# Weight streaming through a bf16 DRAM scratch with HWDGE reloads, plus rescheduled x loads and one conv tap moved to ScalarE

A Trainium2 kernel in raw Bass for eight cores, reviewed for correctness before it was run.

## The reference

~~~python
import jax, jax.numpy as jnp
from jax import lax
import numpy as np
D_MODEL = 1024
BATCH = 16
SEQ = 2048
DEPTH = 1
D_FF = 2816
N_HEADS = 8
QK_NOPE_DIM = 64
QK_ROPE_DIM = 32
QK_HEAD_DIM = QK_NOPE_DIM + QK_ROPE_DIM
V_HEAD_DIM = 64
Q_LORA_RANK = 384
KV_LORA_RANK = 256
CONV_DIM = 1024
CONV_WIDTH = 3
ROPE_THETA = 10000.0
Q_BLOCK = 128
NORM_EPS = 1e-6
ATTN_OUT_DIM = N_HEADS * V_HEAD_DIM
N_BRANCHES = 2
IN_SIZES = (Q_LORA_RANK, KV_LORA_RANK, QK_ROPE_DIM, CONV_DIM, CONV_DIM, CONV_DIM, D_MODEL, D_MODEL)
IN_DIM = sum(IN_SIZES)
IN_SPLITS = tuple(int(s) for s in np.cumsum(IN_SIZES)[:-1])
kernel_name = "hybrid_mla_shortconv_macaron_block"
def rmsnorm(x, gain):
    x32 = x.astype(jnp.float32)
    y = x32 * lax.rsqrt(jnp.mean(x32 * x32, axis=-1, keepdims=True) + NORM_EPS)
    return (y * gain.astype(jnp.float32)).astype(x.dtype)
def swiglu(h, w_gate, w_up, w_down):
    return (jax.nn.silu(h @ w_gate) * (h @ w_up)) @ w_down
def rope(t, positions):
    half = QK_ROPE_DIM // 2
    inv_freq = 1.0 / (ROPE_THETA ** (jnp.arange(half, dtype=jnp.float32) / half))
    ang = positions.astype(jnp.float32)[..., None] * inv_freq
    ang = ang.reshape(ang.shape[:2] + (1,) * (t.ndim - 3) + (half,))
    cos, sin = jnp.cos(ang).astype(t.dtype), jnp.sin(ang).astype(t.dtype)
    t1, t2 = t[..., :half], t[..., half:]
    return jnp.concatenate([t1 * cos - t2 * sin, t1 * sin + t2 * cos], axis=-1)
def causal_block_attention(q, k, v):
    b, s, h, dq = q.shape
    nb = s // Q_BLOCK
    scale = QK_HEAD_DIM ** -0.5
    q_blocks = q.reshape(b, nb, Q_BLOCK, h, dq).transpose(1, 0, 2, 3, 4)
    key_pos = jnp.arange(s)
    def one_block(args):
        qb, blk = args
        scores = jnp.einsum('bqhd,bkhd->bhqk', qb, k).astype(jnp.float32) * scale
        q_pos = blk * Q_BLOCK + jnp.arange(Q_BLOCK)
        mask = key_pos[None, :] <= q_pos[:, None]
        scores = jnp.where(mask[None, None], scores, -1e30)
        p = jax.nn.softmax(scores, axis=-1).astype(v.dtype)
        return jnp.einsum('bhqk,bkhd->bqhd', p, v)
    out = lax.map(one_block, (q_blocks, jnp.arange(nb)))
    return out.transpose(1, 0, 2, 3, 4).reshape(b, s, h * V_HEAD_DIM)
def setup_inputs(seed: int = 0) -> dict:
    key = jax.random.key(seed)
    ks = jax.random.split(key, 32)
    def w(k, shape, fan_in):
        return jax.random.normal(k, shape, jnp.float32) * fan_in ** -0.5
    def gain(k, n):
        return 1.0 + 0.02 * jax.random.normal(k, (n,), jnp.float32)
    positions = jnp.broadcast_to(jnp.arange(SEQ, dtype=jnp.int32)[None, :], (BATCH, SEQ))
    return {
        "x": jax.random.normal(ks[0], (BATCH, SEQ, D_MODEL), jnp.float32),
        "positions": positions,
        "ffn1_norm": gain(ks[1], D_MODEL),
        "ffn1_w_gate": w(ks[2], (D_MODEL, D_FF), D_MODEL),
        "ffn1_w_up": w(ks[3], (D_MODEL, D_FF), D_MODEL),
        "ffn1_w_down": w(ks[4], (D_FF, D_MODEL), D_FF),
        "mix_norm": gain(ks[5], D_MODEL),
        "w_in": w(ks[6], (D_MODEL, IN_DIM), D_MODEL),
        "gate_bias": 0.01 * jax.random.normal(ks[7], (N_BRANCHES * D_MODEL,), jnp.float32),
        "q_a_norm": gain(ks[8], Q_LORA_RANK),
        "w_uq": w(ks[9], (Q_LORA_RANK, N_HEADS * QK_HEAD_DIM), Q_LORA_RANK),
        "kv_a_norm": gain(ks[10], KV_LORA_RANK),
        "w_uk": w(ks[11], (KV_LORA_RANK, N_HEADS * QK_NOPE_DIM), KV_LORA_RANK),
        "w_uv": w(ks[12], (KV_LORA_RANK, N_HEADS * V_HEAD_DIM), KV_LORA_RANK),
        "q_head_norm": gain(ks[13], QK_HEAD_DIM),
        "k_head_norm": gain(ks[14], QK_HEAD_DIM),
        "w_proj_attn": w(ks[15], (ATTN_OUT_DIM, D_MODEL), ATTN_OUT_DIM),
        "conv_w": w(ks[16], (CONV_WIDTH, CONV_DIM), CONV_WIDTH),
        "w_proj_conv": w(ks[17], (CONV_DIM, D_MODEL), CONV_DIM),
        "w_out": w(ks[18], (D_MODEL, D_MODEL), D_MODEL),
        "ffn2_norm": gain(ks[19], D_MODEL),
        "ffn2_w_gate": w(ks[20], (D_MODEL, D_FF), D_MODEL),
        "ffn2_w_up": w(ks[21], (D_MODEL, D_FF), D_MODEL),
        "ffn2_w_down": w(ks[22], (D_FF, D_MODEL), D_FF),
    }
def reference(x, positions, ffn1_norm, ffn1_w_gate, ffn1_w_up, ffn1_w_down,
              mix_norm, w_in, gate_bias, q_a_norm, w_uq, kv_a_norm, w_uk, w_uv,
              q_head_norm, k_head_norm, w_proj_attn, conv_w, w_proj_conv, w_out,
              ffn2_norm, ffn2_w_gate, ffn2_w_up, ffn2_w_down):
    b, s, _ = x.shape
    for _layer in range(DEPTH):
        x = x + 0.5 * swiglu(rmsnorm(x, ffn1_norm), ffn1_w_gate, ffn1_w_up, ffn1_w_down)
        h = rmsnorm(x, mix_norm)
        proj = h @ w_in
        q_lat, kv_lat, k_rope_raw, xc, gB, gC, gate_logits = jnp.split(proj, IN_SPLITS, axis=-1)[:7] + []  if False else jnp.split(proj, IN_SPLITS, axis=-1)[:7]
        gate_logits = proj[..., IN_SPLITS[-1]:] if False else jnp.concatenate([gate_logits, proj[..., IN_SPLITS[-1]:]], axis=-1)
        q = (rmsnorm(q_lat, q_a_norm) @ w_uq).reshape(b, s, N_HEADS, QK_HEAD_DIM)
        c_kv = rmsnorm(kv_lat, kv_a_norm)
        k_nope = (c_kv @ w_uk).reshape(b, s, N_HEADS, QK_NOPE_DIM)
        v = (c_kv @ w_uv).reshape(b, s, N_HEADS, V_HEAD_DIM)
        k_rope = jnp.broadcast_to(k_rope_raw[:, :, None, :], (b, s, N_HEADS, QK_ROPE_DIM))
        k = jnp.concatenate([k_nope, k_rope], axis=-1)
        q = rmsnorm(q, q_head_norm)
        k = rmsnorm(k, k_head_norm)
        q = jnp.concatenate([q[..., :QK_NOPE_DIM], rope(q[..., QK_NOPE_DIM:], positions)], axis=-1)
        k = jnp.concatenate([k[..., :QK_NOPE_DIM], rope(k[..., QK_NOPE_DIM:], positions)], axis=-1)
        y_a = causal_block_attention(q, k, v) @ w_proj_attn
        u = gC * xc
        up = jnp.pad(u, ((0, 0), (CONV_WIDTH - 1, 0), (0, 0)))
        z = conv_w[0] * up[:, :s] + conv_w[1] * up[:, 1:s + 1] + conv_w[2] * up[:, 2:s + 2]
        y_b = (gB * z) @ w_proj_conv
        gates = jax.nn.sigmoid(gate_logits + gate_bias)
        merged = gates[..., :D_MODEL] * y_a + gates[..., D_MODEL:] * y_b
        x = x + merged @ w_out
        x = x + 0.5 * swiglu(rmsnorm(x, ffn2_norm), ffn2_w_gate, ffn2_w_up, ffn2_w_down)
    return x
~~~

## The kernel before

This version passed the check below.

Parts that the change does not touch are left out, as marked.

~~~python
import math
import numpy as np
import concourse.bass as bass
import concourse.mybir as mybir
from concourse.bass_utils import run_bass_kernel_spmd
F32 = mybir.dt.float32
BF16 = mybir.dt.bfloat16
I32 = mybir.dt.int32
AF = mybir.ActivationFunctionType
ALU = mybir.AluOpType
AX = mybir.AxisListType
NCORES = 8
S = 2048
D = 1024
DFF = 2816
NH = 8
DQK = 96
QL = 384
KVL = 256
TOK = 4096
G = 512
TPG = G // 128
NG = TOK // G
GPS = S // G
NTILE = TOK // 128
NFC = DFF // 128
EPS = 1e-6
NSLOT = 4
SLOTF = 5632
SM_SHIFT = math.sqrt(96.0)
KR = [(0, 4), (4, 11), (11, 22)]
NDELAY = 2
P_G1, P_GM, P_G2 = 0, 8, 16
P_GQ, P_GKV = 24, 27
P_GQH, P_GKH = 29, 125
P_GB = 221
P_CW = 237
P_INVF = 261
P_ID = 277
P_TRI = 405
P_GQC = 533
P_GKC = 534
NPAR = 535
# ... lines 44 to 57 left out
class FW:
# ... lines 59 to 68 left out
    def new_sem(self, name):
        self.sems[name] = self.nc.alloc_semaphore(name)
        return name
    def new_dma_sem(self, name):
        k = self.new_sem("d_" + name)
        self.dma_vals[k] = 0
# ... lines 75 to 119 left out
    def op(self, engname, fn, reads=(), writes=(), signal=True):
# ... lines 121 to 141 left out
        return ev
    def dma(self, issuer, semk, fns, reads=(), writes=()):
        eng = self.E[issuer]
        reads = self._flat(reads)
# ... lines 146 to 160 left out
    def wait(self, engname, reads):
        eng = self.E[engname]
        self._emit_waits(eng, self._collect(eng, self._flat(reads), ()))
    def final_wait(self, engname, semks):
        eng = self.E[engname]
        for semk in semks:
# ... lines 167 to 192 left out
FFN_GU = 2 * 8 * 128
FFN_D = NFC * 128
RING = 14336
UQKV = 3 * 768 + 2 * 1024
NWS = 16
def piece_sizes():
# ... lines 199 to 212 left out
    return sz
def stage_order(ng):
    st = [("f1", 0)]
    if ng > 1:
# ... lines 217 to 223 left out
def pack_weights(inp):
    f32 = np.float32
    def kt(w):
        K, N = w.shape
# ... lines 228 to 288 left out
def build_program(ng=NG, order=None):
    recording = order is None
    order = [] if recording else order
    nc = bass.Bass("TRN2", target_bir_lowering=False)
    sizes = piece_sizes()
    offs = {}
    o = 0
    for n, F in sizes.items():
        offs[n] = o
        o += F
    WTOT = o
    x_d = nc.dram_tensor("x", [NG, 128, 8, G], F32, kind="ExternalInput").ap()
    pos_d = nc.dram_tensor("pos", [128, NTILE], I32, kind="ExternalInput").ap()
    par_d = nc.dram_tensor("par", [128, NPAR], F32, kind="ExternalInput").ap()
    ws_d = nc.dram_tensor("ws", [128, WTOT], F32, kind="ExternalInput").ap()
    out_d = nc.dram_tensor("out", [NG, 128, 8, G], F32, kind="ExternalOutput").ap()
    fw = FW(nc)
    sb = nc.alloc_sbuf_tensor
    op = fw.op
    par = sb("par_sb", [128, NPAR], F32)
    d_parg = Dep("parg")
    d_par = [Dep("par"), d_parg]
    pos_t = sb("pos_sb", [128, NTILE], I32)
    d_pos = Dep("pos")
    identb = sb("identb", [128, 128], BF16)
    d_id = Dep("id")
    trib = sb("trib", [128, 128], BF16)
    d_tri = Dep("tri")
    sinT = sb("sinT", [128, NTILE, 16], F32)
    cosT = sb("cosT", [128, NTILE, 16], F32)
    d_sin, d_cos = Dep("sin"), Dep("cos")
# ... lines 320 to 326 left out
    d_x = [[Dep(f"x{i}_{c}") for c in range(8)] for i in range(2)]
    hTb = [sb(f"hT{i}", [128, 8, G], BF16) for i in range(2)]
    d_hTb = [[Dep(f"hT{i}_{c}") for c in range(8)] for i in range(2)]
    actT = sb("actT", [128, NFC, G], BF16)
    d_act = [Dep(f"act{c}") for c in range(NFC)]
    KT = sb("KT", [128, NH, S], BF16)
    d_KT = [Dep(f"KT{t}") for t in range(S // 128)]
    Vc = sb("Vc", [128, S // 128, NH, 65], BF16)
    d_V = [Dep(f"V{t}") for t in range(S // 128)]
    QT = sb("QT", [128, NH, G], BF16)
    d_QT = [Dep(f"QT{t}") for t in range(TPG)]
    attn_tok = sb("attn_tok", [128, TPG, 512], BF16)
    d_atok = [Dep(f"atok{t}") for t in range(TPG)]
    attnT = sb("attnT", [128, 4, G], BF16)
    d_attnT = [Dep(f"attnT{t}") for t in range(TPG)]
    convT = sb("convT", [128, 8, G], BF16)
    d_conv = [Dep(f"conv{c}") for c in range(8)]
    mrgT = QT
    d_mrg = [Dep(f"mrg{c}") for c in range(8)]
    carry = sb("carry", [128, 8, 2], F32)
    d_carry = [Dep(f"carry{c}") for c in range(8)]
    ring = sb("ring", [128, RING], BF16)
    s_w = [fw.new_dma_sem(f"w{i}") for i in range(NWS)]
    uqkv = sb("uqkv", [128, UQKV], BF16)
    d_uqkv = Dep("uqkv")
    wqv = uqkv[:, 0:2304].rearrange("p (k n) -> p k n", k=3)
    wkv = uqkv[:, 2304:4352].rearrange("p (k n) -> p k n", k=2)
    sqb = [sb(f"sq{i}", [128, G], F32) for i in range(2)]
    d_sq = [Dep(f"sq{i}") for i in range(2)]
    onesB = sb("onesB", [128, 128], BF16)
    d_onesB = Dep("onesB")
    accs = [sb(f"acc{i}", [128, G], F32) for i in range(2)]
    d_accs = [Dep(f"acc{i}") for i in range(2)]
    sqv = [t[:].bitcast(BF16) for t in sqb]
    acc3 = [sqv[0][:, 0:512], sqv[0][:, 512:1024], sqv[1][:, 0:512]]
    d_acc3 = [d_sq[0], d_sq[0], d_sq[1]]
    rbc = sb("rbc", [128, G], F32)
    d_rbc = Dep("rbc")
    rbcv = rbc[:].bitcast(BF16)
# ... lines 366 to 387 left out
    def act_view(c0, nch, dtype, n):
        ap = actT[:, c0:c0 + nch, :].rearrange("p a b -> p (a b)")
        if dtype == F32:
            ap = ap.bitcast(F32)
        return ap[:, 0:n], [d_act[c] for c in range(c0, c0 + nch)]
    conv_f = convT[:].rearrange("p a b -> p (a b)")
    SQ = conv_f[:, 0:3072].bitcast(F32).rearrange("p (h d) -> p h d", h=16)
# ... lines 395 to 407 left out
    for i in range(4):
        a_, d_ = act_view(18 + i, 1, BF16, 512)
        pt.append(a_)
        d_pt.append(d_)
    rec = sb("rec", [128, 4], F32)
# ... lines 413 to 415 left out
    d_xcs = [units[0][1], units[1][1]]
    zb = [units[2][0], units[3][0]]
    d_zb = [units[2][1], units[3][1]]
    ubv = [act_view(8 + 3 * i, 3, F32, 514) for i in range(2)]
    ub = [u[0] for u in ubv]
    d_ub = [u[1] for u in ubv]
    sa = [units[0][0], units[1][0]]
    d_sa = [units[0][1], units[1][1]]
# ... lines 424 to 438 left out
    pools = {}
    banks = [nc.alloc_psum_tensor(f"bank{i}", [128, 512], F32) for i in range(8)]
    d_bank = [Dep(f"bank{i}", excl=True) for i in range(8)]
    ALLB = tuple(range(8))
    def psum(pool=ALLB):
        i = pools.get(pool, 0)
        pools[pool] = i + 1
        i = pool[i % len(pool)]
        return banks[i], d_bank[i]
    def bview(bank):
        return bank[:].bitcast(BF16).rearrange("p (a b) -> p a b", a=8)
    s_set = fw.new_dma_sem("set")
    s_uq = fw.new_dma_sem("uq")
    s_xin = [[fw.new_dma_sem(f"xin{i}_{c}") for c in range(8)] for i in range(2)]
    s_xout = [[fw.new_dma_sem(f"xout{i}_{c}") for c in range(8)] for i in range(2)]
    ws = {"next": 0, "use": 0, "head": 0, "live": [], "old": [], "held": []}
    wdep = {}
    def w_fill(limit=None):
        while ws["next"] < (len(order) if limit is None else limit):
            i = ws["next"]
            F = sizes[order[i]]
            off = ws["head"]
            if off + F > RING:
                off = 0
            for (a, b, j) in ws["live"]:
                if a < off + F and off < b:
                    return
            if i >= NWS and any(j <= i - NWS for (_, _, j) in ws["live"]):
                return
            kill = [e for e in ws["old"] if e[0] < off + F and off < e[1]]
            ws["old"] = [e for e in ws["old"] if not (e[0] < off + F and off < e[1])]
            extra = [wdep[j] for (_, _, j) in kill]
            if i >= NWS:
                extra.append(wdep[i - NWS])
            d = Dep(f"wp{i}")
            wdep[i] = d
            wo_ = offs[order[i]]
            fw.dma("pool", s_w[i % NWS],
                   [lambda e, off=off, wo_=wo_, F=F: e.dma_start(out=ring[:, off:off + F], in_=ws_d[:, wo_:wo_ + F])],
                   writes=[d] + extra)
            ws["live"].append((off, off + F, i))
            ws["next"] += 1
            ws["head"] = off + F
    def w_release(i):
        for e in ws["live"]:
            if e[2] == i:
                ws["live"].remove(e)
                ws["old"].append(e)
                return
    def w_get(name, keep=()):
        if recording:
            order.append(name)
            return ring[:, 0:sizes[name]], Dep("none")
        i = ws["use"]
        ws["use"] += 1
        assert order[i] == name, (order[i], name)
        for (hn, hi) in list(ws["held"]):
            if hn not in keep:
                w_release(hi)
                ws["held"].remove((hn, hi))
        w_fill()
        assert i in wdep, ("weight piece not issued", name)
        ws["held"].append((name, i))
        off = [e[0] for e in ws["live"] if e[2] == i][0]
        return ring[:, off:off + sizes[name]], wdep[i]
    def rsqrt_small(dst, d_dst, src, d_src, n, mul):
        ra = n_ra[:, 0:n]
        op("act", lambda e: e.activation(out=ra, in_=src, func=AF.Ln, scale=mul, bias=epsT[:]),
           reads=[d_src, d_epsT], writes=[d_nra])
        op("act", lambda e: e.activation(out=dst, in_=ra, func=AF.Exp, scale=-0.5), reads=[d_nra], writes=[d_dst])
    def norm_sq(xb, c, ai=0):
        dst, d_dst = (accs[ai], d_accs[ai]) if c == 0 else (sqb[c % 2], d_sq[c % 2])
        op("act", lambda e: e.activation(out=dst[:], in_=xres[xb][:, c, :], func=AF.Square),
           reads=[d_x[xb][c]], writes=[d_dst])
    def norm_add(c, ai=0):
        acc, d_acc = accs[ai], d_accs[ai]
        b = c % 2
        op("dve", lambda e: e.tensor_tensor(out=acc[:], in0=acc[:], in1=sqb[b][:], op=ALU.add),
           reads=[d_acc, d_sq[b]], writes=[d_acc])
    def norm_stat(xb, c, ai=0):
        norm_sq(xb, c, ai)
        if c > 0:
            norm_add(c, ai)
    def gain_only(xb, hb, gcol, c, eng, d_g):
        g_ = par[:, gcol + c:gcol + c + 1]
        if eng == "act":
            op("act", lambda e: e.activation(out=hTb[hb][:, c, :], in_=xres[xb][:, c, :], func=AF.Copy, scale=g_),
               reads=[d_x[xb][c], d_g], writes=[d_hTb[hb][c]])
        else:
            op("dve", lambda e: e.tensor_scalar(out=hTb[hb][:, c, :], in0=xres[xb][:, c, :], scalar1=g_, scalar2=None, op0=ALU.mult),
               reads=[d_x[xb][c], d_g], writes=[d_hTb[hb][c]])
    def ln_table():
        op("act", lambda e: e.activation(out=n_ra[:, 0:1], in_=epsT[:], func=AF.Ln), reads=[d_epsT], writes=[d_nra])
    def rms_of(pb, dpb):
        op("act", lambda e: e.activation(out=rbc[:], in_=pb[:], func=AF.Ln, bias=epsT[:]),
           reads=[dpb, d_epsT], writes=[d_rbc])
        op("act", lambda e: e.activation(out=rbc[:], in_=rbc[:], func=AF.Exp, scale=-0.5),
           reads=[d_rbc], writes=[d_rbc])
    def norm_direct(pb, dpb):
# ... lines 538 to 541 left out
        rms_of(pb, dpb)
    def norm_finish(pool):
        pb, dpb = psum(pool)
        for i in range(3):
            op("pe", lambda e, i=i: e.matmul(pb[:], lhsT=onesB[:], rhs=acc3[i], start=(i == 0), stop=(i == 2)),
               reads=[d_onesB, d_acc3[i]], writes=[dpb], signal=(i == 2))
        rms_of(pb, dpb)
    def norm_split(ai=0, parts=None):
        acc, d_acc = accs[ai], d_accs[ai]
        p3, d3 = (acc3, d_acc3) if parts is None else parts
        op("dve", lambda e: e.tensor_copy(out=p3[0], in_=acc[:]), reads=[d_acc], writes=[d3[0]])
        op("dve", lambda e: e.tensor_tensor(out=acc[:], in0=acc[:], in1=p3[0], op=ALU.subtract),
           reads=[d_acc, d3[0]], writes=[d_acc])
        op("dve", lambda e: e.tensor_copy(out=p3[1], in_=acc[:]), reads=[d_acc], writes=[d3[1]])
        op("dve", lambda e: e.tensor_tensor(out=p3[2], in0=acc[:], in1=p3[1], op=ALU.subtract),
           reads=[d_acc, d3[1]], writes=[d3[2]])
    if ng > 1:
        hTb.append(KT[:, :, S - G:S])
        d_hTb.append([[Dep(f"hT2_{c}"), d_KT[12:16]] for c in range(8)])
    hN = KT[:, :, S // 2:S // 2 + G]
    d_hN = [Dep(f"hN{c}") for c in range(8)]
    d_KTn = d_KT[8:12]
    def norm_apply(xb, hb, gcol, c):
        dst, d_dst = (hN, [d_hN[c]] + (d_KTn if c == 0 else [])) if hb is None else (hTb[hb], [d_hTb[hb][c]])
        op("dve", lambda e: e.scalar_tensor_tensor(out=dst[:, c, :], in0=xres[xb][:, c, :],
                                                    scalar=par[:, gcol + c:gcol + c + 1], in1=rbc[:],
                                                    op0=ALU.mult, op1=ALU.mult),
           reads=[d_x[xb][c], d_rbc, d_par], writes=d_dst)
    FB, AB = (0, 1, 2, 3), (4, 5, 6, 7)
    def ffn(xb, hb, f, sched, stats_after=False, tail_store=None, cold=None):
        hT, d_hT = hTb[hb], d_hTb[hb]
        def gu_mm(parts, ks, h_, d_h, last=()):
# ... lines 574 to 655 left out
    def latents(hb, g):
# ... lines 657 to 659 left out
        ST = {}
# ... lines 661 to 748 left out
        def t_q(tt):
# ... lines 750 to 760 left out
            op("dve", lambda e: e.tensor_tensor(out=qr_t[:], in0=qr_t[:],
                                                 in1=par[:, None, P_GQH + 64:P_GQH + 96].broadcast_to([128, NH, 32]), op=ALU.mult),
               reads=[d_qr, d_par], writes=[d_qr])
            cosb = cosT[:, gt_, None, :].broadcast_to([128, NH, 16])
            sinb = sinT[:, gt_, None, :].broadcast_to([128, NH, 16])
# ... lines 766 to 780 left out
        def t_tr(tt):
            st = gi * TPG + tt
            tsl = slice(tt * 128, (tt + 1) * 128)
            tq, d_tq = psum(AB)
# ... lines 785 to 792 left out
            op("dve", lambda e: e.tensor_scalar(out=QT[0:96, :, tsl], in0=tqv[0:96, :, :],
                                                 scalar1=par[0:96, P_GQC:P_GQC + 1], scalar2=None, op0=ALU.mult),
               reads=[d_tq, d_par], writes=[d_QT[tt]])
            op("act", lambda e: e.activation(out=KT[0:96, :, st * 128:(st + 1) * 128], in_=tkv[0:96, :, :], func=AF.Copy,
                                              scale=par[0:96, P_GKC:P_GKC + 1]),
               reads=[d_tk, d_par], writes=[d_KT[st]])
        return lat_pe, lat_stat, kr_pe, lat_fin, t_mm, t_stat, t_q, t_k, t_tr
    def latent_sched(xb, hb, g, norm):
        lat_pe, lat_stat, kr_pe, lat_fin, t_mm, t_stat, t_q, t_k, t_tr = latents(hb, g)
        L = lambda f, *a: (lambda: f(*a))
        sc = {4: [L(lat_pe, 0), L(lat_pe, 1)],
# ... lines 804 to 807 left out
        if norm:
            sc[0] = [L(norm_split, 1)]
            sc[1] = [L(norm_finish, (4, 5))]
            sc[2] = [L(norm_apply, xb, hb, P_GM, c) for c in range(5)]
            sc[3] = [L(norm_apply, xb, hb, P_GM, c) for c in range(5, 8)]
        for tt in range(TPG):
            s0 = 9 + 5 * tt
            for i, f in ((0, t_mm), (1, t_stat), (2, t_q), (3, t_k)):
                sc.setdefault(s0 + i, []).append(L(f, tt))
            sc.setdefault(s0 + 5, []).append(L(t_tr, tt))
        return sc
    def rope(dst1, dst2, t1, t2, cosb, sinb, tmp, d_tmp, reads, writes, eng="dve"):
        a, b_, c_, d_ = tmp
        da, db, dc, dd = d_tmp
        op(eng, lambda e: e.tensor_tensor(out=a, in0=t1, in1=cosb, op=ALU.mult), reads=reads, writes=[da])
        op(eng, lambda e: e.tensor_tensor(out=b_, in0=t2, in1=sinb, op=ALU.mult), reads=reads, writes=[db])
        op(eng, lambda e: e.tensor_tensor(out=c_, in0=t1, in1=sinb, op=ALU.mult), reads=reads, writes=[dc])
        op(eng, lambda e: e.tensor_tensor(out=d_, in0=t2, in1=cosb, op=ALU.mult), reads=reads, writes=[dd])
        op(eng, lambda e: e.tensor_tensor(out=dst1, in0=a, in1=b_, op=ALU.subtract), reads=[da, db], writes=writes)
        op(eng, lambda e: e.tensor_tensor(out=dst2, in0=c_, in1=d_, op=ALU.add), reads=[dc, dd], writes=writes)
    SB_, OB_, CB_ = (0, 1, 2), (3, 4), (5, 6, 7)
    def mixer(xb, hb, g, side_m4):
        gi = g % GPS
        hT, d_hT = hTb[hb], d_hTb[hb]
        dq = []
        def conv_stream():
            for u in range(24):
                c, i_ = u // 3, u % 3
                b = c % 2
                if i_ == 0:
                    wt, dw = w_get(f"conv{c}")
                    wv = wt.rearrange("p (k i m) -> p k i m", k=8, i=3)
                    cb = []
                if i_ == 1:
                    while dq:
                        dq.pop(0)()
                cb.append(psum(CB_))
                pb_, dpb_ = cb[i_]
                wi = (0, 2, 1)[i_]
                for k in range(8):
                    op("pe", lambda e, k=k, wv=wv, pb_=pb_, wi=wi: e.matmul(pb_[:], lhsT=wv[:, k, wi, :], rhs=hT[:, k, :],
                                                                           start=(k == 0), stop=(k == 7)),
                       reads=[dw, d_hT[k]], writes=[dpb_], signal=(k == 7))
                    if k == 7 and i_ == 0:
                        if gi <= 1:
                            op("act", lambda e, b=b, pb_=pb_: e.activation(out=xcs[b][:], in_=pb_[:], func=AF.Copy),
                               reads=[dpb_], writes=[d_xcs[b]])
                        else:
                            op("dve", lambda e, b=b, pb_=pb_: e.tensor_copy(out=xcs[b][:], in_=pb_[:]), reads=[dpb_], writes=[d_xcs[b]])
                    elif k == 7 and i_ == 1:
                        conv_gate(c, b, cb)
                    elif k == 7 and i_ == 2:
                        dq.append(lambda c=c, b=b, pb_=pb_, dpb_=dpb_: op("dve", lambda e: e.tensor_tensor(
                            out=convT[:, c, :], in0=pb_[:], in1=zb[b][:], op=ALU.mult), reads=[dpb_, d_zb[b]], writes=[d_conv[c]]))
                    yield
        def conv_gate(c, b, cb):
            pg, dpg = cb[1]
            cw0 = P_CW + c * 3
            if gi == 0:
                op("dve", lambda e: e.memset(ub[b][:, 0:2], 0.0), writes=[d_ub[b]])
            else:
                op("dve", lambda e: e.tensor_copy(out=ub[b][:, 0:2], in_=carry[:, c, :]), reads=[d_carry[c]], writes=[d_ub[b]])
            op("dve", lambda e: e.tensor_tensor(out=ub[b][:, 2:514], in0=pg[:], in1=xcs[b][:], op=ALU.mult),
               reads=[dpg, d_xcs[b]], writes=[d_ub[b]])
            dq.append(lambda: op("dve", lambda e: e.tensor_copy(out=carry[:, c, :], in_=ub[b][:, 512:514]),
                                 reads=[d_ub[b]], writes=[d_carry[c]]))
            dq.append(lambda: op("dve", lambda e: e.tensor_scalar(out=zb[b][:], in0=ub[b][:, 0:512],
                                                                   scalar1=par[:, cw0:cw0 + 1], scalar2=None, op0=ALU.mult),
                                 reads=[d_ub[b], d_par], writes=[d_zb[b]]))
            for k_ in (1, 2):
                dq.append(lambda k_=k_: op("dve", lambda e: e.scalar_tensor_tensor(
                    out=zb[b][:], in0=ub[b][:, k_:k_ + 512], scalar=par[:, cw0 + k_:cw0 + k_ + 1], in1=zb[b][:],
                    op0=ALU.mult, op1=ALU.add), reads=[d_ub[b], d_par, d_zb[b]], writes=[d_zb[b]]))
        qb = gi
        nkt = 4 * qb + 4
        sc = 1.0 / math.sqrt(DQK)
        steps = [(h, kt) for h in range(NH) for kt in range(nkt)]
        st_state = {}
        def emit_S(si):
            h, kt = steps[si]
            jmin = max(0, kt - 4 * qb)
            c0 = jmin * 128
            n = 512 - c0
            ps, dps = psum(SB_)
            op("pe", lambda e: e.matmul(ps[:, 0:n], lhsT=KT[0:96, h, kt * 128:(kt + 1) * 128], rhs=QT[0:96, h, c0:512],
                                        start=True, stop=True),
               reads=[d_KT[kt]] + d_QT[jmin:], writes=[dps])
            pb = si % 4
            op("act", lambda e: e.activation(out=pt[pb][:, 0:n], in_=ps[:, 0:n], func=AF.Exp, scale=sc, bias=negM[:]),
               reads=[dps, d_negM], writes=[d_pt[pb]])
            if kt >= 4 * qb:
# ... lines 899 to 901 left out
        LOOK = 3
        nxt = 0
        i_ = pools.get(AB, 0)
        free = [AB[(i_ + n) % 4] for n in range(2)]
        pools[CB_] = [n for n in range(3) if CB_[n] in free][0]
        conv = conv_stream()
        cm = 0
        ns = len(steps)
        for si, (h, kt) in enumerate(steps):
            if si == 0:
                while cm < 5:
# ... lines 913 to 916 left out
                nxt = 3
            while cm < 192 and (cm < 12 or cm * (ns - 3) < si * 192):
                next(conv)
                cm += 1
            while nxt < ns and nxt <= si + LOOK:
                emit_S(nxt)
                nxt += 1
            for _ in range(1 if ns >= 64 else 2):
                if dq:
                    dq.pop(0)()
            pb, jmin = st_state.pop(si)
            ob = OB_[h % 2]
            Ob, dOb = banks[ob], d_bank[ob]
            Ov = Ob[:, 0:260].rearrange("p (j d) -> p j d", j=4)
            for j in range(jmin, 4):
                last = (kt == 4 * qb + j)
                op("pe", lambda e, j=j, jmin=jmin, pb=pb, kt=kt, h=h, Ov=Ov, last=last: e.matmul(
                    Ov[:, j, :], lhsT=pt[pb][:, (j - jmin) * 128:(j - jmin + 1) * 128], rhs=Vc[:, kt, h, :],
                    start=(kt == 0 and j == 0), stop=last, skip_group_check=True),
                   reads=[d_pt[pb], d_V[kt]], writes=[dOb], signal=(j == 3))
            if kt == nkt - 1:
# ... lines 938 to 941 left out
        for _ in conv:
            pass
        while dq:
            dq.pop(0)()
        def attn_tr():
# ... lines 947 to 956 left out
        for c in range(8):
# ... lines 958 to 963 left out
            for k in range(8):
                op("pe", lambda e, k=k, wv=wv, pga=pga: e.matmul(pga[:], lhsT=wv[:, 12 + k, :], rhs=hT[:, k, :],
                                                                 start=(k == 0), stop=(k == 7)),
                   reads=[dw, d_hT[k]], writes=[dpga], signal=(k == 7))
            op("act", lambda e, b=b, c=c, pga=pga: e.activation(out=sa[b][:], in_=pga[:], func=AF.Sigmoid,
                                                                 bias=par[:, P_GB + c:P_GB + c + 1]),
               reads=[dpga, d_par], writes=[d_sa[b]])
            for k in range(8):
                op("pe", lambda e, k=k, wv=wv, pgb=pgb: e.matmul(pgb[:], lhsT=wv[:, 20 + k, :], rhs=hT[:, k, :],
                                                                 start=(k == 0), stop=(k == 7)),
                   reads=[dw, d_hT[k]], writes=[dpgb], signal=(k == 7))
            if c == 0:
                attn_tr()
            op("act", lambda e, b=b, c=c, pgb=pgb: e.activation(out=sbb[b][:], in_=pgb[:], func=AF.Sigmoid,
                                                                 bias=par[:, P_GB + 8 + c:P_GB + 9 + c]),
               reads=[dpgb, d_par], writes=[d_sbb[b]])
            for k in range(8):
                op("pe", lambda e, k=k, wv=wv, pyb=pyb: e.matmul(pyb[:], lhsT=wv[:, k, :], rhs=convT[:, k, :],
# ... lines 982 to 992 left out
            op("dve", lambda e, b=b, c=c: e.tensor_tensor(out=mrgT[:, c, :], in0=m1[b][:], in1=m2[b][:], op=ALU.add),
               reads=[d_m1[b], d_m2[b]], writes=[d_mrg[c]] + (d_QT if c == 0 else []))
            for t in side_m4.get(c, ()):
                t()
        def wo_mm(c, ks, wv, dw, po, dpo):
            for k in ks:
                op("pe", lambda e, k=k: e.matmul(po[:], lhsT=wv[:, k, :], rhs=mrgT[:, k, :], start=(k == 0), stop=(k == 7)),
                   reads=[dw, d_mrg[k]] + (d_QT if c == 7 and k == 7 else []), writes=[dpo], signal=(k == 7))
        def wo_ev(c, po, dpo):
            op("dve", lambda e: e.tensor_tensor(out=xres[xb][:, c, :], in0=po[:], in1=xres[xb][:, c, :], op=ALU.add),
               reads=[dpo, d_x[xb][c]], writes=[d_x[xb][c]])
            for t in side_m4.get(8 + c, ()):
                t()
        WB = (4, 5, 6, 7, 0, 1, 6, 0)
# ... lines 1007 to 1014 left out
            wo_ev(c, po, dpo)
        for c in range(3, 8):
            wt, dw = w_get(f"wo{c}")
            wv = wt.rearrange("p (k m) -> p k m", k=8)
            po, dpo = banks[WB[c]], d_bank[WB[c]]
            wo_mm(c, range(8), wv, dw, po, dpo)
            wo_ev(c, po, dpo)
        pools[FB] = 1
    def load_x(g, c):
        xb = g % 2
        fw.dma("sp", s_xin[xb][c], [lambda e: e.dma_start(out=xres[xb][:, c, :], in_=x_d[g, :, c, :])], writes=[d_x[xb][c]])
    def store_x(g, c):
        xb = g % 2
        fw.dma("sp", s_xout[xb][c], [lambda e: e.dma_start(out=out_d[g, :, c, :], in_=xres[xb][:, c, :])], reads=[d_x[xb][c]])
    s_parg = fw.new_dma_sem("parg")
    s_tr = fw.new_dma_sem("tr")
    load_x(0, 0)
    fw.dma("sp", s_parg, [lambda e: e.dma_start(out=par[:, 0:P_GQH], in_=par_d[:, 0:P_GQH])], writes=[d_parg])
    for c in range(1, 8):
        load_x(0, c)
    fw.dma("sp", s_set, [lambda e: e.dma_start(out=par[:, P_GQH:NPAR], in_=par_d[:, P_GQH:NPAR]),
                         lambda e: e.dma_start(out=pos_t[:], in_=pos_d[:, :])], writes=[d_par[0], d_pos])
    op("dve", lambda e: e.memset(hTb[1][:, 0, :], 0.0), writes=[d_hTb[1][0]])
    op("dve", lambda e: e.memset(epsT[:], EPS), writes=[d_epsT])
    op("dve", lambda e: e.memset(onesD[:], 1.0 / D), writes=[d_ones])
    op("dve", lambda e: e.memset(onesB[:], 1.0 / D), writes=[d_onesB])
    op("dve", lambda e: e.memset(onecB[:], 1.0), writes=[d_onecB])
    op("dve", lambda e: e.memset(Vc[:, :, :, 64:65], 1.0), writes=d_V)
    for i in range(20):
        op("pe", lambda e: e.matmul(banks[7][:], lhsT=hTb[1][:, 0, 0:128], rhs=hTb[1][:, 0, :], start=True, stop=True),
           reads=[d_hTb[1][0]], writes=[d_bank[7]])
    if not recording:
        w_fill(1)
        fw.wait("pool", [d_x[0][2]])
        w_fill(2)
        fw.wait("pool", [d_x[0][6]])
        w_fill()
    ln_table()
    for c in range(8):
        gain_only(0, 0, P_G1, c, "dve" if c % 2 else "act", d_parg)
        norm_sq(0, c)
        if 1 < c:
            norm_add(c - 1)
    op("dve", lambda e: e.tensor_copy(out=identb[:], in_=par[:, P_ID:P_ID + 128]), reads=[d_par], writes=[d_id])
    op("dve", lambda e: e.tensor_copy(out=trib[:], in_=par[:, P_TRI:P_TRI + 128]), reads=[d_par], writes=[d_tri])
    op("dve", lambda e: e.memset(negM[:], -SM_SHIFT), writes=[d_negM])
    op("dve", lambda e: e.tensor_copy(out=posf[:], in_=pos_t[:]), reads=[d_pos], writes=[d_posf])
    TWO_PI = 2.0 * math.pi
    C1 = 6.28125
    C2 = TWO_PI - C1
    def angles():
        op("dve", lambda e: e.tensor_tensor(out=tA[:], in0=posf[:, :, None].broadcast_to([128, NTILE, 16]),
                                             in1=par[:, None, P_INVF:P_INVF + 16].broadcast_to([128, NTILE, 16]), op=ALU.mult),
           reads=[d_posf, d_par], writes=d_tA)
    def reduce_angle(shift):
        op("dve", lambda e: e.tensor_scalar(out=tB[:], in0=tA[:], scalar1=shift, scalar2=None, op0=ALU.add),
# ... lines 1071 to 1080 left out
    def sine(dst, d_dst):
        op("act", lambda e: e.activation(out=dst[:], in_=tB[:], func=AF.Sin), reads=d_tB, writes=[d_dst])
    def load_uqkv():
        fw.dma("pool", s_uq, [lambda e: e.dma_start(out=uqkv[:], in_=ws_d[:, offs["uqkv"]:offs["uqkv"] + UQKV])],
               writes=[d_uqkv])
    def merged(*ds):
# ... lines 1087 to 1091 left out
    L = lambda f, *a: (lambda: f(*a))
    stages = stage_order(ng)
    hb_of = {st: i % 2 for i, st in enumerate(stages)}
    if ng > 1:
        hb_of[("mx", 1)] = 2
    def plain_norm(xb, hb, gcol, stats, pool=AB):
        sc = {}
        n = 0
        if stats:
            for c in range(8):
                sc[c // 2] = sc.get(c // 2, []) + [L(norm_stat, xb, c)]
            n = 4
        sc[n] = sc.get(n, []) + [norm_split]
        sc[n + 1] = [L(norm_finish, pool)]
        for c in range(8):
            sc[n + 2 + c // 2] = sc.get(n + 2 + c // 2, []) + [L(norm_apply, xb, hb, gcol, c)]
        return sc
    for i, (kind, g) in enumerate(stages):
        xb = g % 2
        hb = hb_of[(kind, g)]
        nk, ng_ = stages[i + 1] if i + 1 < len(stages) else (None, None)
        if nk is not None:
            nhb = hb_of[(nk, ng_)]
        if kind == "mx":
            if nk == "f1":
                sm_ = plain_norm(ng_ % 2, nhb, P_G1, True, (0,))
            else:
                sm_ = {}
                for c in range(8):
                    sm_[8 + c] = [L(gain_only, xb, nhb, P_G2, c, "act", d_par), L(norm_sq, xb, c)]
                    if c > 1:
                        sm_[8 + c].append(L(norm_add, c - 1))
                sm_[15].append(ln_table)
                if g + 1 < ng:
                    sm_[0] = [L(norm_split, 1)]
                    sm_[1] = [L(norm_finish, (0,))]
                    for c in range(8):
                        sm_.setdefault(2 + c // 2, []).append(L(norm_apply, (g + 1) % 2, 2, P_GM, c))
            mixer(xb, hb, g, sm_)
            continue
        if nk == "mx" and kind == "f1" and ng_ == g:
            sched = {}
        elif nk == "mx":
            sched = latent_sched(ng_ % 2, nhb, ng_, stages[i - 1] != ("mx", g))
        elif nk == "f2":
            sched = plain_norm(ng_ % 2, nhb, P_G2, True)
        elif nk == "f1":
            sched = plain_norm(ng_ % 2, nhb, P_G1, True)
        else:
            sched = {}
        cold = (P_G1, 8) if i == 0 else (P_G2, 4) if kind == "f2" and stages[i - 1] == ("mx", g) else None
        if i == 0:
            if ng > 1:
                nsched = {16 + n: t for n, t in sched.items()}
                for c in range(8):
                    def lx(c=c):
                        fw.wait("sp", [d_act[4 + 3 * c // 2]])
                        load_x(1, c)
                    nsched[4 + 3 * c // 2] = nsched.get(4 + 3 * c // 2, []) + [lx]
                sched = nsched
            for n, t in ((8, angles), (9, L(reduce_angle, 0.0)), (11, L(sine, sinT, d_sin)),
                         (12, L(reduce_angle, 0.5 * math.pi)), (14, L(sine, cosT, d_cos)), (26, load_uqkv)):
                sched[n] = sched.get(n, []) + [t]
        if kind == "f1":
            ffn(xb, hb, "f1", sched, stats_after=True, cold=cold)
        else:
            def tail(c, g=g):
                store_x(g, c)
                if g == ng - 1 and c == 3:
                    for i in range(16):
                        fw.dma("sp", s_tr, [lambda e, i=i: e.dma_start_transpose(out=KT[:, i // 2, (i % 2) * 128:(i % 2) * 128 + 128],
                                                                                 in_=hTb[0][:, 0, 128:256])],
                               reads=[d_hTb[0][0]] if i == 0 else [], writes=d_KT if i == 0 else [])
                if c == 7 and g + 2 < ng:
                    for c_ in range(8):
                        load_x(g + 2, c_)
            ffn(xb, hb, "f2", sched, tail_store=tail, cold=cold)
    if recording:
        return order
    fw.final_wait("sp", [s for l in s_xout for s in l] + [s_tr])
    assert ws["use"] == len(order)
    fw.replay()
    return nc, WTOT, fw
_CACHE = {}
def kernel(**inputs):
    x = np.asarray(inputs["x"], np.float32)
    positions = np.asarray(inputs["positions"], np.int32)
    if "nc" not in _CACHE:
        _CACHE["nc"] = build_program(order=build_program())
    nc, WTOT, fw = _CACHE["nc"]
    ws = pack_weights(inputs)
    assert ws.shape == (128, WTOT), (ws.shape, WTOT)
    par = pack_params(inputs)
    in_maps = []
    for c in range(NCORES):
        xc = x[2 * c:2 * c + 2].reshape(NG, G, 8, 128).transpose(0, 3, 2, 1)
        pc = np.ascontiguousarray(positions[2 * c:2 * c + 2].reshape(NTILE, 128).T)
        in_maps.append({"x": np.ascontiguousarray(xc), "pos": pc, "par": par, "ws": ws})
    res = run_bass_kernel_spmd(nc, in_maps, core_ids=list(range(NCORES)))
    out = np.stack([np.asarray(r["out"], np.float32).transpose(0, 3, 2, 1).reshape(2, S, D) for r in res.results], axis=0)
    return out.reshape(16, S, D)
~~~

## The change

Each weight piece is cast from fp32 by the Pool DMA only on its first one to three uses. On one of those uses the bf16 piece in the ring is written to the DRAM scratch `wscr`, and every later use reloads it from there through the SP queue without a cast. The ring bookkeeping now keeps the unoverwritten fragments of old pieces, because two queues fill the ring. The loads of x for later groups move into the conv stream of the mixer, the first conv tap goes to ScalarE when `gi == 0`, and the trailing transposes are dropped.

~~~diff
--- before.py
+++ after.py
@@ -300,8 +300,9 @@
     x_d = nc.dram_tensor("x", [NG, 128, 8, G], F32, kind="ExternalInput").ap()
     pos_d = nc.dram_tensor("pos", [128, NTILE], I32, kind="ExternalInput").ap()
     par_d = nc.dram_tensor("par", [128, NPAR], F32, kind="ExternalInput").ap()
     ws_d = nc.dram_tensor("ws", [128, WTOT], F32, kind="ExternalInput").ap()
+    scr_d = nc.dram_tensor("wscr", [128, WTOT], BF16, kind="Internal").ap()
     out_d = nc.dram_tensor("out", [NG, 128, 8, G], F32, kind="ExternalOutput").ap()
     fw = FW(nc)
     sb = nc.alloc_sbuf_tensor
     op = fw.op
@@ -346,8 +347,9 @@
     carry = sb("carry", [128, 8, 2], F32)
     d_carry = [Dep(f"carry{c}") for c in range(8)]
     ring = sb("ring", [128, RING], BF16)
     s_w = [fw.new_dma_sem(f"w{i}") for i in range(NWS)]
+    s_wh = [fw.new_dma_sem(f"wh{i}") for i in range(NWS)]
     uqkv = sb("uqkv", [128, UQKV], BF16)
     d_uqkv = Dep("uqkv")
     wqv = uqkv[:, 0:2304].rearrange("p (k n) -> p k n", k=3)
     wkv = uqkv[:, 2304:4352].rearrange("p (k n) -> p k n", k=2)
@@ -450,8 +452,18 @@
     s_set = fw.new_dma_sem("set")
     s_uq = fw.new_dma_sem("uq")
     s_xin = [[fw.new_dma_sem(f"xin{i}_{c}") for c in range(8)] for i in range(2)]
     s_xout = [[fw.new_dma_sem(f"xout{i}_{c}") for c in range(8)] for i in range(2)]
+    copy_at = {n: (0, 1, 1, 2)[i % 4] for i, n in enumerate(sizes)}
+    seen = {}
+    occ = []
+    for n in order:
+        occ.append(seen.get(n, 0))
+        seen[n] = occ[-1] + 1
+    s_cp = [fw.new_dma_sem(f"cp{i}") for i in range(8)]
+    d_cp = [Dep(f"cp{i}") for i in range(8)]
+    d_scr = {n: Dep("scr_" + n) for n in sizes}
+    ncp = [0]
     ws = {"next": 0, "use": 0, "head": 0, "live": [], "old": [], "held": []}
     wdep = {}
     def w_fill(limit=None):
         while ws["next"] < (len(order) if limit is None else limit):
@@ -465,18 +477,29 @@
                     return
             if i >= NWS and any(j <= i - NWS for (_, _, j) in ws["live"]):
                 return
             kill = [e for e in ws["old"] if e[0] < off + F and off < e[1]]
-            ws["old"] = [e for e in ws["old"] if not (e[0] < off + F and off < e[1])]
+            old = []
+            for (a, b, j) in ws["old"]:
+                if a < off + F and off < b:
+                    old += [(a_, b_, j) for (a_, b_) in ((a, off), (off + F, b)) if a_ < b_]
+                else:
+                    old.append((a, b, j))
+            ws["old"] = old
             extra = [wdep[j] for (_, _, j) in kill]
             if i >= NWS:
                 extra.append(wdep[i - NWS])
             d = Dep(f"wp{i}")
             wdep[i] = d
             wo_ = offs[order[i]]
-            fw.dma("pool", s_w[i % NWS],
-                   [lambda e, off=off, wo_=wo_, F=F: e.dma_start(out=ring[:, off:off + F], in_=ws_d[:, wo_:wo_ + F])],
-                   writes=[d] + extra)
+            if occ[i] > copy_at[order[i]]:
+                fw.dma("sp", s_wh[i % NWS],
+                       [lambda e, off=off, wo_=wo_, F=F: e.dma_start(out=ring[:, off:off + F], in_=scr_d[:, wo_:wo_ + F])],
+                       reads=[d_scr[order[i]]], writes=[d] + extra)
+            else:
+                fw.dma("pool", s_w[i % NWS],
+                       [lambda e, off=off, wo_=wo_, F=F: e.dma_start(out=ring[:, off:off + F], in_=ws_d[:, wo_:wo_ + F])],
+                       writes=[d] + extra)
             ws["live"].append((off, off + F, i))
             ws["next"] += 1
             ws["head"] = off + F
     def w_release(i):
@@ -499,8 +522,14 @@
         w_fill()
         assert i in wdep, ("weight piece not issued", name)
         ws["held"].append((name, i))
         off = [e[0] for e in ws["live"] if e[2] == i][0]
+        if occ[i] == copy_at[name] and seen[name] > occ[i] + 1:
+            k = ncp[0] % 8
+            ncp[0] += 1
+            wo_, F = offs[name], sizes[name]
+            fw.dma("sp", s_cp[k], [lambda e: e.dma_start(out=scr_d[:, wo_:wo_ + F], in_=ring[:, off:off + F])],
+                   reads=[wdep[i]], writes=[d_scr[name], d_cp[k]])
         return ring[:, off:off + sizes[name]], wdep[i]
     def rsqrt_small(dst, d_dst, src, d_src, n, mul):
         ra = n_ra[:, 0:n]
         op("act", lambda e: e.activation(out=ra, in_=src, func=AF.Ln, scale=mul, bias=epsT[:]),
@@ -825,9 +854,9 @@
         op(eng, lambda e: e.tensor_tensor(out=d_, in0=t2, in1=cosb, op=ALU.mult), reads=reads, writes=[dd])
         op(eng, lambda e: e.tensor_tensor(out=dst1, in0=a, in1=b_, op=ALU.subtract), reads=[da, db], writes=writes)
         op(eng, lambda e: e.tensor_tensor(out=dst2, in0=c_, in1=d_, op=ALU.add), reads=[dc, dd], writes=writes)
     SB_, OB_, CB_ = (0, 1, 2), (3, 4), (5, 6, 7)
-    def mixer(xb, hb, g, side_m4):
+    def mixer(xb, hb, g, side_m4, gload):
         gi = g % GPS
         hT, d_hT = hTb[hb], d_hTb[hb]
         dq = []
         def conv_stream():
@@ -835,8 +864,10 @@
                 c, i_ = u // 3, u % 3
                 b = c % 2
                 if i_ == 0:
                     wt, dw = w_get(f"conv{c}")
+                    if gload is not None:
+                        load_x(gload, c)
                     wv = wt.rearrange("p (k i m) -> p k i m", k=8, i=3)
                     cb = []
                 if i_ == 1:
                     while dq:
@@ -870,11 +901,15 @@
             op("dve", lambda e: e.tensor_tensor(out=ub[b][:, 2:514], in0=pg[:], in1=xcs[b][:], op=ALU.mult),
                reads=[dpg, d_xcs[b]], writes=[d_ub[b]])
             dq.append(lambda: op("dve", lambda e: e.tensor_copy(out=carry[:, c, :], in_=ub[b][:, 512:514]),
                                  reads=[d_ub[b]], writes=[d_carry[c]]))
-            dq.append(lambda: op("dve", lambda e: e.tensor_scalar(out=zb[b][:], in0=ub[b][:, 0:512],
-                                                                   scalar1=par[:, cw0:cw0 + 1], scalar2=None, op0=ALU.mult),
-                                 reads=[d_ub[b], d_par], writes=[d_zb[b]]))
+            if gi == 0:
+                op("act", lambda e: e.activation(out=zb[b][:], in_=ub[b][:, 0:512], func=AF.Copy, scale=par[:, cw0:cw0 + 1]),
+                   reads=[d_ub[b], d_par], writes=[d_zb[b]])
+            else:
+                dq.append(lambda: op("dve", lambda e: e.tensor_scalar(out=zb[b][:], in0=ub[b][:, 0:512],
+                                                                       scalar1=par[:, cw0:cw0 + 1], scalar2=None, op0=ALU.mult),
+                                     reads=[d_ub[b], d_par], writes=[d_zb[b]]))
             for k_ in (1, 2):
                 dq.append(lambda k_=k_: op("dve", lambda e: e.scalar_tensor_tensor(
                     out=zb[b][:], in0=ub[b][:, k_:k_ + 512], scalar=par[:, cw0 + k_:cw0 + k_ + 1], in1=zb[b][:],
                     op0=ALU.mult, op1=ALU.add), reads=[d_ub[b], d_par, d_zb[b]], writes=[d_zb[b]]))
@@ -1026,9 +1061,8 @@
     def store_x(g, c):
         xb = g % 2
         fw.dma("sp", s_xout[xb][c], [lambda e: e.dma_start(out=out_d[g, :, c, :], in_=xres[xb][:, c, :])], reads=[d_x[xb][c]])
     s_parg = fw.new_dma_sem("parg")
-    s_tr = fw.new_dma_sem("tr")
     load_x(0, 0)
     fw.dma("sp", s_parg, [lambda e: e.dma_start(out=par[:, 0:P_GQH], in_=par_d[:, 0:P_GQH])], writes=[d_parg])
     for c in range(1, 8):
         load_x(0, c)
@@ -1126,9 +1160,9 @@
                     sm_[0] = [L(norm_split, 1)]
                     sm_[1] = [L(norm_finish, (0,))]
                     for c in range(8):
                         sm_.setdefault(2 + c // 2, []).append(L(norm_apply, (g + 1) % 2, 2, P_GM, c))
-            mixer(xb, hb, g, sm_)
+            mixer(xb, hb, g, sm_, g + 1 if 1 <= g and g + 1 < ng else None)
             continue
         if nk == "mx" and kind == "f1" and ng_ == g:
             sched = {}
         elif nk == "mx":
@@ -1156,20 +1190,12 @@
             ffn(xb, hb, "f1", sched, stats_after=True, cold=cold)
         else:
             def tail(c, g=g):
                 store_x(g, c)
-                if g == ng - 1 and c == 3:
-                    for i in range(16):
-                        fw.dma("sp", s_tr, [lambda e, i=i: e.dma_start_transpose(out=KT[:, i // 2, (i % 2) * 128:(i % 2) * 128 + 128],
-                                                                                 in_=hTb[0][:, 0, 128:256])],
-                               reads=[d_hTb[0][0]] if i == 0 else [], writes=d_KT if i == 0 else [])
-                if c == 7 and g + 2 < ng:
-                    for c_ in range(8):
-                        load_x(g + 2, c_)
             ffn(xb, hb, "f2", sched, tail_store=tail, cold=cold)
     if recording:
         return order
-    fw.final_wait("sp", [s for l in s_xout for s in l] + [s_tr])
+    fw.final_wait("sp", [s for l in s_xout + [s_cp] for s in l])
     assert ws["use"] == len(order)
     fw.replay()
     return nc, WTOT, fw
 _CACHE = {}
~~~

## The check

The check is the build for the chip, then a run in the instruction-level simulator with its race detector on. The run must end, and the outputs must be finite and agree with the reference within bounds. The ways it can end:

A. it passes
B. a data race: two accesses to the same memory (SBUF, PSUM or DRAM) that nothing orders, a PSUM bank conflict among them
C. a semaphore race: a wait that different increments can meet, or an increment or clear that is not ordered with a wait and can change what the wait sees
D. deadlock or hang: instructions wait on each other for ever, whether the build finds the cycle, the simulator stops, or the run times out
E. NaN or inf turns up in an output or on the way
F. wrong values: finite, but they differ from the reference by more than the check allows
G. a read of memory that was never written or still holds another tile's data, or an access out of bounds
H. the build refuses the kernel: no space, an operand or instruction that the hardware rules do not allow, or a check of the builder such as low-precision accumulation
I. the chip stops the program with an error

## The review, before the run

**Scratch written before it is read.** A reload is emitted by `w_fill` ahead of use, while the copy is emitted in `w_get` of occurrence `copy_at[name]`. If the reload came first, `d_scr` would have no writer and the read would return NaN.
- The guard `any(j <= i - NWS for (_, _, j) in ws["live"])` limits the lookahead to fewer than 16 pieces.
- The closest repeats of a name are in the back-to-back stages f1(0) and f1(1). One FFN stage streams about 22 gate/up pieces and 8 down pieces, so repeats are about 30 apart.
- The copy is therefore always emitted first, and `reads=[d_scr[order[i]]]` makes SP wait for it. `occ` and `copy_at` agree on both sides, and `seen[name] > occ[i] + 1` skips only copies that nobody reads.

**Ring reuse with two issuers.** Previously, dropping a partly overwritten `old` entry was harmless because Pool issued every load in order. That no longer holds with SP and Pool both filling.
- The new loop keeps `(a, off)` and `(off + F, b)` when non-empty, so a second overlapping load still gets `wdep[j]` in `extra`.
- By then `wdep[j]` names the first overwriting load as its writer. That costs some serialization but is safe.
- The copy-out is a reader of `wdep[i]`, registered while the piece is held. Any load that overwrites it must wait for the copy.

**Semaphores.**
- `s_w` is incremented only by Pool and `s_wh` only by SP. Reuse of index `i % NWS` is chained by `extra.append(wdep[i - NWS])`. When i-32 and i share `s_w` and i-16 used `s_wh`, the order follows through i-16.
- `s_cp` rotates over 8, and `writes=[d_scr[name], d_cp[k]]` stops copy n+8 from being issued before copy n has landed. A late wait on the smaller value is already met and cannot be met early. This avoids the two-DMAs-on-one-semaphore trap that the Trainium skill describes under "DMA: Bandwidth & Descriptors".
- The net addition is 16 + 8 - 1 = 23 semaphores, for roughly 75 DMA semaphores. That is below the 256 on the core, of which some are reserved.
- `final_wait` flattens `s_xout + [s_cp]` correctly.

**Deadlock.** SP now carries x loads, stores, copies and reloads in order. Each wait refers to an event emitted earlier. Old pieces are released only at a later `w_get`, after the signalled `k == 7` matmul of the visible loops. The emission order is thus a valid execution order. The kept, partly accumulated pieces in the omitted `ffn` code rest on the previous version having passed.

**x loads.** `gload` is g+1 for g from 1 to 6, so x2 to x7 are each loaded once, chunk by chunk with `conv{c}`. The visible branches imply f2(g-1), mx(g), f1(g+1). The target buffer was therefore stored by f2(g-1), and `writes=[d_x[xb][c]]` waits for that store. The first consumer is `norm_stat` in `side_m4`, which is emitted after `for _ in conv: pass`.

**ScalarE tap.** The `zb[b]` write is now emitted immediately, not queued.
- Readers of `zb[b]` from chunk c-2 are already emitted, because `while dq` drains at `i_ == 1` before `conv_gate`.
- The two accumulating taps remain queued behind it, and `d_ub[b]`, `d_zb[b]` order DVE against ACT in both directions.
- A Copy with a per-partition scale is already used in `gain_only`.

**Types and shapes.** Ring and `wscr` are both bf16, so the SP transfers do not cast. The skill's DMA page reserves casts for the Pool queue, and the casting loads stay there. Reloaded bits equal the original cast, so numerics do not change. The closures in `w_get` capture variables local to each call.

**Recording pass.** `order` is empty there, `occ` is empty, and `w_get` returns before using it.

**Dropped transposes.** Nothing read their output, and `s_tr` is gone from both places.

**Least trust.** The fragment list together with `wdep` chaining across Pool and SP deserves the least, because the wait elision in `FW` is not visible. SP-to-SP ordering did work before, in `store_x` followed by `load_x`.

A 0.81, B 0.05, C 0.04, D 0.03, E 0.01, F 0.02, G 0.02, H 0.01, I 0.01

Forecast: A

## The result

The version passed the check. It also gave the right result on a Trainium2 chip.

## An earlier try

An earlier version of this change failed with a data race:

~~~text
RaceCondition: Single-core race (core 0)
WRITE(ring) without proper synchronization with prior op READ(ring) which is PE instruction #343, but this WRITE is only synchronized with PE instructions through #342. The current op is SDMA packets on HWDGE queue of SP (qSPDynamicHW) engines 0,1,2,3,4,5,6,7,8,9,10,11,12,13,14,15 (#26 on engine 0).
Prior Instruction I-460 :  PE Matmult out=[dt.float32@bank1_set:[[512, 128], [1, 512]]] in=[dt.bfloat16@KT_set+1024:[[16384, 128], [1, 512]], dt.bfloat16@ring_set+12288:[[14336, 128], [1, 128]]] start_tensor_calc=True stop_tensor_calc=False tile_size=(128, 128) tile_position=(0, 0) 
Current Instruction I-31166 :  SP DMACopy out=[dt.bfloat16@ring_set+11264:[[14336, 128], [1, 2048]]] in=[dt.bfloat16@wscr_set:[[206336, 128], [1, 2048]]] queue=qSPDynamicHW mode=Copy oob_is_err=True cce_op=AluOpType.bypass single_packet=False ant_dge_precooked=True  update:S[d_w14]+=16
~~~

From that version to this one:

~~~diff
--- before.py
+++ after.py
@@ -342,18 +342,19 @@
     d_attnT = [Dep(f"attnT{t}") for t in range(TPG)]
     convT = sb("convT", [128, 8, G], BF16)
     d_conv = [Dep(f"conv{c}") for c in range(8)]
     mrgT = QT
     d_mrg = [Dep(f"mrg{c}") for c in range(8)]
     carry = sb("carry", [128, 8, 2], F32)
     d_carry = [Dep(f"carry{c}") for c in range(8)]
     ring = sb("ring", [128, RING], BF16)
     s_w = [fw.new_dma_sem(f"w{i}") for i in range(NWS)]
+    s_wh = [fw.new_dma_sem(f"wh{i}") for i in range(NWS)]
     uqkv = sb("uqkv", [128, UQKV], BF16)
     d_uqkv = Dep("uqkv")
     wqv = uqkv[:, 0:2304].rearrange("p (k n) -> p k n", k=3)
     wkv = uqkv[:, 2304:4352].rearrange("p (k n) -> p k n", k=2)
     sqb = [sb(f"sq{i}", [128, G], F32) for i in range(2)]
     d_sq = [Dep(f"sq{i}") for i in range(2)]
     onesB = sb("onesB", [128, 128], BF16)
     d_onesB = Dep("onesB")
     accs = [sb(f"acc{i}", [128, G], F32) for i in range(2)]
@@ -471,27 +472,33 @@
             off = ws["head"]
             if off + F > RING:
                 off = 0
             for (a, b, j) in ws["live"]:
                 if a < off + F and off < b:
                     return
             if i >= NWS and any(j <= i - NWS for (_, _, j) in ws["live"]):
                 return
             kill = [e for e in ws["old"] if e[0] < off + F and off < e[1]]
-            ws["old"] = [e for e in ws["old"] if not (e[0] < off + F and off < e[1])]
+            old = []
+            for (a, b, j) in ws["old"]:
+                if a < off + F and off < b:
+                    old += [(a_, b_, j) for (a_, b_) in ((a, off), (off + F, b)) if a_ < b_]
+                else:
+                    old.append((a, b, j))
+            ws["old"] = old
             extra = [wdep[j] for (_, _, j) in kill]
             if i >= NWS:
                 extra.append(wdep[i - NWS])
             d = Dep(f"wp{i}")
             wdep[i] = d
             wo_ = offs[order[i]]
             if occ[i] > copy_at[order[i]]:
-                fw.dma("sp", s_w[i % NWS],
+                fw.dma("sp", s_wh[i % NWS],
                        [lambda e, off=off, wo_=wo_, F=F: e.dma_start(out=ring[:, off:off + F], in_=scr_d[:, wo_:wo_ + F])],
                        reads=[d_scr[order[i]]], writes=[d] + extra)
             else:
                 fw.dma("pool", s_w[i % NWS],
                        [lambda e, off=off, wo_=wo_, F=F: e.dma_start(out=ring[:, off:off + F], in_=ws_d[:, wo_:wo_ + F])],
                        writes=[d] + extra)
             ws["live"].append((off, off + F, i))
             ws["next"] += 1
             ws["head"] = off + F
~~~

## Which parts matter

Each of these was run through the same check:

- the change without its part at lines 476 to 503 (from `fw.dma("pool", s_w[i % NWS],`) of the kernel before: passed the check

## Why

**Ring reuse across two queues.** The earlier try decides this place. Its report says an SP load writing `ring_set+11264`, 2048 wide, from `wscr` was not ordered after a PE read at `ring_set+12288`.

The offsets can be counted if an FFN stage streams 22 pieces of `FFN_GU` = 2048 and then 8 of `FFN_D` = 2816. The `ffn` body is left out, so this order is an inference.
- Seven gate/up pieces fill `RING` = 14336 exactly, so pieces 19, 20 and 21 sit at 10240, 12288 and 0.
- Down pieces 22 to 25 start at 2048, 4864, 7680 and 10496. Pieces 26 to 29 start at 0, 2816, 5632 and 8448.
- Piece 30 lands at 11264 to 13312, and 30 % 16 = 14. Offset, size and `d_w14` all match the report.

In the earlier try, load 25 (10496 to 13312) removed the whole entry of piece 20 from `ws["old"]`. Load 29 (8448 to 11264) then removed the whole entry of piece 25. Load 30 found nothing to kill, so its only extra dependency was `wdep[14]`. While every load sat on Pool this was harmless, because load 30 followed load 29 in program order. On SP nothing replaced that order.

The present version keeps the uncovered rest: `((a, off), (off + F, b)) if a_ < b_`. After load 29 the fragment (11264, 13312) of piece 25 survives, so load 30 takes `wdep[25]`. If `FW` then holds load 29 as the latest writer of `wdep[25]`, the chain is readers of piece 20, load 25, readers of piece 25, load 29, load 30.

**Load semaphores.** The earlier try also signalled both queues on `s_w[i % NWS]`. Now SP uses `s_wh`, and `extra.append(wdep[i - NWS])` chains reuse of an index. Both repairs came together, and no run separates them. The report names a missing wait on a PE read, which a second semaphore set would not supply. What sharing alone would do is not run.

**Scratch.** The copy is issued in `w_get` of occurrence `copy_at[name]`. It has `reads=[wdep[i]], writes=[d_scr[name], d_cp[k]]`, and the reload has `reads=[d_scr[order[i]]]`. The fill guard `j <= i - NWS` keeps lookahead under 16 pieces, while an FFN name repeats about 30 pieces later at the closest, so the copy is emitted first. A much larger lookahead could emit a reload before its copy, when `d_scr` would hold no writer (not run). `d_cp[k]` keeps two copies from being in flight on one `s_cp` entry.

**The part left out.** Without the lines from `fw.dma("pool", s_w[i % NWS],` the change passed. By its line range that part holds the SP reload and, it appears, the copy-out. So the moved x loads, the ScalarE tap and the dropped transposes hold without it. That run does not test the fragment list against two issuers.

**x loads.** `load_x(gload, c)` writes `d_x[xb][c]`, so it waits for the earlier store of that buffer. `gload` runs from 2 to 7, once each.

**ScalarE tap.** At `i_ == 1` the queue `dq` is drained before `conv_gate`. Earlier readers of `zb[b]` are therefore emitted before the new writer, and `d_zb[b]` orders the engines. The last earlier multiply that reads `zb[b]` belongs to chunk c-2 and is emitted by the drain of chunk c-1 at the latest; what chunk c's own drain finds in the queue is chunk c-1's work on the other buffer.

**Not settled.** `FW`'s wait collection is left out, so how it elides waits cannot be read here; the passing run is evidence for this kernel's order of calls.

## On a chip

The version gave the right result on a Trainium2 chip, which the result states. The Trainium skill, under "DMA: Bandwidth & Descriptors", says that the ordering a kernel author has between DMAs is the completion semaphore, so correctness on other timings rests on the waits the race detector checked, and one right chip run does not sample every interleaving. Whether the change is faster is not shown.

## The review in hindsight

The forecast was right, and the deciding step was in "Ring reuse with two issuers". There the review saw that dropping a partly overwritten `old` entry "was harmless because Pool issued every load in order. That no longer holds with SP and Pool both filling", and that the kept fragments restore the wait. The earlier try shows what the ring code did without them, with one semaphore set also shared by both queues: a race on `ring`, the letter B the review kept at 0.05.

The review also closed the scratch question with a count, fewer than 16 pieces of lookahead against about 30 between repeats, and the semaphore question with the `wdep[i - NWS]` chain.

One real weakness is that the ring argument was stated without offsets. Placing pieces 19 to 30 by hand, as above, would have shown the exact pair of loads that need the fragment and the chain that covers it. It also said that `wdep[j]` by then names the first overwriting load, which depends on how `FW` records writers; those lines are left out, and the review did name `FW` as unseen.

## What to carry to other kernels

When a stream of loads is split over two queues, look for every place where the old code relied on one queue's program order, and replay the allocator with real offsets until two loads in turn overlap one old piece. Bookkeeping that forgets a region after a partial overwrite can be safe with one issuer and race with two, as the earlier try did here. When DMA output goes through DRAM and back, check that the write-out is emitted before the read-back and that the read-back waits for its completion semaphore, since the Trainium skill says that a shared queue or engine does not order them.
